# A change to a kernel

A Trainium2 kernel in raw Bass. Each change is traced through the code before it is run; then its result is given, and at the end why.

## The inputs

From the reference program:

~~~python
D_MODEL = 1024
BATCH = 1
SEQ = 512
DEPTH = 2
CHUNK = 64
Q_BLOCK = 128
PLE_DIM = 256
EPS = 1e-6
NEG_INF = -1e30
SGU_WIDTH = 512
SGU_GROUPS = 4
SGU_GROUP_DIM = SGU_WIDTH // SGU_GROUPS
SGU_BLOCK = 128
POOL_WINDOWS = (2, 4, 8, 16)
POOL_WIDTH = 512
POOL_GROUPS = len(POOL_WINDOWS)
POOL_GROUP_DIM = POOL_WIDTH // POOL_GROUPS
MLA_HEADS = 4
MLA_NOPE = 128
MLA_ROPE = 64
MLA_QK = MLA_NOPE + MLA_ROPE
MLA_V = 128
MLA_WIDTH = MLA_HEADS * MLA_V
MLA_Q_RANK = 256
MLA_KV_RANK = 128
ROPE_THETA = 10000.0
SB_HEADS = 4
SB_HEAD_DIM = 128
SB_WIDTH = SB_HEADS * SB_HEAD_DIM
N_BRANCH = 4
IN_SIZES = (SGU_WIDTH, SGU_WIDTH, SGU_WIDTH,
            POOL_WIDTH, POOL_WIDTH,
            MLA_Q_RANK, MLA_KV_RANK, MLA_ROPE, MLA_WIDTH,
            SB_WIDTH, SB_WIDTH, SB_WIDTH, SB_WIDTH,
            N_BRANCH * D_MODEL)
N_IN = sum(IN_SIZES)
kernel_name = 'hybrid_gated_parallel_streaming_block'
~~~

The reference program's inputs, by name, type and shape:

~~~text
x: float32 [1, 512, 1024]
p: float32 [2, 1, 512, 256]
positions: int32 [1, 512]
norm_g: float32 [2, 1024]
w_in: float32 [2, 1024, 9664]
ln_v_g: float32 [2, 512]
ln_v_b: float32 [2, 512]
sgu_w: float32 [2, 4, 128, 128]
sgu_b: float32 [2, 4, 128]
w_a_out: float32 [2, 512, 1024]
pool_w: float32 [2, 4, 128, 128]
pool_scale: float32 [2, 512]
w_b_out: float32 [2, 512, 1024]
cq_norm_g: float32 [2, 256]
w_uq: float32 [2, 256, 768]
ckv_norm_g: float32 [2, 128]
w_ukv: float32 [2, 128, 1024]
q_norm_g: float32 [2, 192]
k_norm_g: float32 [2, 192]
w_c_out: float32 [2, 512, 1024]
w_d_out: float32 [2, 512, 1024]
w_o: float32 [2, 1024, 1024]
w_ple: float32 [2, 256, 1024]
ple_norm_g: float32 [2, 1024]
w_ple_gate: float32 [2, 1024, 1024]
~~~

## The kernel

This version passes the check below. Parts that the changes do not touch are left out, as marked.

~~~python
from contextlib import ExitStack
import numpy as np
import concourse.bass as bass
from concourse import mybir
F32 = mybir.dt.float32
F32R = mybir.dt.float32r
BF16 = mybir.dt.bfloat16
I32 = mybir.dt.int32
U16 = mybir.dt.uint16
ALU = mybir.AluOpType
ACT = mybir.ActivationFunctionType
AXIS_X = mybir.AxisListType.X
P = 128
D_MODEL, SEQ, DEPTH = 1024, 512, 2
KD = D_MODEL // P
TB = SEQ // P
G = 4
PLE = 256
ROPE = 64
HALF = ROPE // 2
QK = P + ROPE
EPS = 1e-6
NEG = -1e30
# ... lines 24 to 28 left out
PAIR = 2
# ... lines 30 to 66 left out
CC, CONSTS = columns(("ident", P), ("ones", P), ("negtri", P), ("neg_i", P), ("mask_c", P), ("mask_d", P),
                     ("keep", 1), ("inv_edge", G * PAD), ("inv_win", G), ("freq", 1))
SM, SMALL = columns(("eps_v", TB), ("root", TB), ("r", TB), ("lat_sum", 2 * TB), ("lat_root", 2 * TB),
                    ("lat_inv", 2 * TB), ("bn", 6 * TB), ("mv", 2 * TB), ("ln_root", TB), ("ln_inv", TB),
# ... lines 71 to 82 stand in the diff
PIECES = ((0, 512), (512, 1024), (1024, TRI))
GROUPS = ((3,), (2, 0), (1,))
TWO_PI = (6.28125, 0.0019350051879882812, 3.019916050561733e-07)
PI_IN = 3.1415925
ROUND = 12582912.0
def after(n):
    assert n >= 0
    return n + 1
# ... lines 91 to 96 left out
def build(nc, x_in, p_in, pos_in, w_in, par_in, rows_in, const_in, out):
    ctx = ExitStack()
    with ctx:
        def sb(name, shape, dt=F32):
            return ctx.enter_context(nc.sbuf_tensor(name, shape, dt))
# ... lines 102 to 104 left out
        WIDE = G * SEQ
# ... lines 106 to 111 left out
        ident = sb("ident", [P, P])
# ... lines 113 to 132 left out
        def plan(start, stop, *items):
            made, o = [], int(start * K)
            for name, shape, dt in items:
                made.append(at(name, o, [P, *shape], dt))
                o += -(-int(np.prod(shape)) * 4 // 32) * 32
            assert o <= stop * K <= ARENA, (items, o)
            return made
        act_hi = at("act_hi", 0, [P, 2 * WIDE], F32R, act_at)
        act_lo = at("act_lo", 2 * WIDE * 4, [P, 2 * WIDE], F32R, act_at)
# ... lines 142 to 158 left out
        lo_1, hi_0, lo_0 = plan(58, 64, *[(n, [SEQ], F32R) for n in ("pool_lo1", "pool_hi0", "pool_lo0")])
        pool_hi, pool_lo = (hi_0, hi_1, hi_2, hi_3), (lo_0, lo_1, lo_2, lo_3)
        (krr,) = plan(83, 84, ("krr", [TB, 2, HALF], F32))
        pos_i, pos_f, freq = plan(22, 23, ("pos_i", [TB], I32), ("pos_f", [TB], F32), ("freq", [G + 1], F32))
        ang, turns, freq_b = plan(22.5, 24, ("ang", [TB, HALF], F32), ("turns", [TB, HALF], F32), ("freq_b", [P], F32))
        (freq_row,) = plan(21.5, 22, ("freq_row", [HALF], F32))
        (c_st,) = plan(16, 20, ("c_st", [CONSTS], F32))
        (merged,) = plan(0, 16, ("merged", [KD, SEQ], F32))
        (mix_t,) = plan(16, 24, ("mix_t", [G, SEQ], F32))
        kn_hi, kn_lo, qn_hi, qn_lo, kr_hi, kr_lo, qr_hi, qr_lo = plan(
# ... lines 169 to 184 stand in the diff
        dq_hi, dq_lo, dk_hi, dk_lo, z_s, sp, s_hi, s_lo = plan(
            40, 72, *[(n, [SEQ], F32R) for n in ("dq_hi", "dq_lo", "dk_hi", "dk_lo")],
            ("z_s", [TRI], F32), ("sp", [TRI], F32), ("s_hi", [SLOTS * P], F32R), ("s_lo", [SLOTS * P], F32R))
        sz_a, sz_d = plan(81, 85, *[(n, [SEQ], F32) for n in ("sz_a", "sz_d")])
        s_half, s_turned = plan(48, 53, ("s_half", [TRI], F32)) + plan(72, 77, ("s_turned", [TRI], F32))
# ... lines 190 to 199 left out
        ps = ctx.enter_context(nc.psum_tensor("ps", [P, 8 * 512], F32))
        def bank(b, n=512):
            return ps[:, b * 512:b * 512 + n]
        def banks(b, n, width):
            return ps[:, b * 512:(b + n) * 512].rearrange("p (b c) -> p b c", b=n)[:, :, 0:width]
        def sem(name):
            return ctx.enter_context(nc.semaphore(name))
        def sems(names):
            return [sem(n) for n in names.split()]
        landed = [sem(f"landed{d}") for d in range(KD)]
        pos_loaded, par_loaded, const_loaded, rows_loaded, p_loaded, out_stored = sems(
            "pos_loaded par_loaded const_loaded rows_loaded p_loaded out_stored")
        first_hi_made, first_lo_made, last_half = sems("first_hi_made first_lo_made last_half")
        raw_loaded = [sem(f"raw_loaded{s}") for s in range(RING)]
        slot_done = [sem(f"slot_done{s}") for s in range(RING)]
        w_hi_made, w_lo_made, mix_lo_made, mix_hi_kept = sems("w_hi_made w_lo_made mix_lo_made mix_hi_kept")
        dve_step, act_step = sems("dve_step act_step")
        ones_made, consts_made, rope_args, rope_sines, freq_made, freq_ready, freq_taken = sems(
            "ones_made consts_made rope_args rope_sines freq_made freq_ready freq_taken")
        hx_hi_made, hx_made, n_squared, n_summed, n_split, n_total, n_root = sems(
            "hx_hi_made hx_made n_squared n_summed n_split n_total n_root")
        gain_diag, gain_ready, gain_taken, h_scaled, h_hi_made, h_made = sems(
            "gain_diag gain_ready gain_taken h_scaled h_hi_made h_made")
        lat_squared, lat_var, lat_root, lat_scaled, lat_taken, lat_ready, lat_hi_made, lat_made = sems(
            "lat_squared lat_var lat_root lat_scaled lat_taken lat_ready lat_hi_made lat_made")
        ln_var, ln_root, ln_taken, vn_hi_made, ln_made, wsum_ready, off_made = sems(
            "ln_var ln_root ln_taken vn_hi_made ln_made wsum_ready off_made")
        bx_copied, trail_made, v_ready, v_hi_made, v_made = sems("bx_copied trail_made v_ready v_hi_made v_made")
        pool_hi_made, pool_made, p_ready, pooled, bz_tanh, b_made, b_hi_made, act_b_made = sems(
            "pool_hi_made pool_made p_ready pooled bz_tanh b_made b_hi_made act_b_made")
        mix_ready, mix_taken, krr_made = sems("mix_ready mix_taken krr_made")
# ... lines 231 to 238 stand in the diff
            "z_ready z_masked z_log past_made a_exp a_halved a_merged a_made a_split od_ready od_gated od_hi_made act_d_made")
        az_tanh, az_taken, a_gated, a_hi_made, act_a_made, dz_tanh, dz_taken = sems(
            "az_tanh az_taken a_gated a_hi_made act_a_made dz_tanh dz_taken")
        g_tanh, y_ready, y_taken, m_done = sems("g_tanh y_ready y_taken m_done")
        x_moved, ple_hx_made, o_squared, o_summed, o_split, o_total, o_root, o_inv, p_split = sems(
            "x_moved ple_hx_made o_squared o_summed o_split o_total o_root o_inv p_split")
        e_ready, e_taken, gate_scaled, gate_tanh, x_made = sems("e_ready e_taken gate_scaled gate_tanh x_made")
# ... lines 246 to 249 left out
        def sm(name, i=None, n=1):
            s = SM[name]
            return small[:, s] if i is None else small[:, s.start + i:s.start + i + n]
# ... lines 253 to 262 left out
        def by_tile(t, a, b):
            return t[:, a:b].bitcast(U16).rearrange("p (t c u) -> p t u c", c=P, u=2)
        def plane_tiles(t, a, b):
            return t[:, a:b].bitcast(U16).rearrange("p (t u c) -> p t u c", u=2, c=P)
        def slot(q, k=0):
            return (3 * q + k) * P
        def queries_of(t, kb):
# ... lines 270 to 276 stand in the diff
        def tile(t, i, n=SEQ):
            return t[:, i * n:(i + 1) * n]
# ... lines 279 to 336 left out
        def _(sync):
# ... lines 338 to 343 left out
            def turn(lp, first):
                for b in range(first, first + 3):
                    sync.wait_ge(t_split, after(lp * 6 + b))
# ... lines 347 to 354 stand in the diff
            def load_x(d):
                sync.dma_start(tile(x, d), x_in[:, d * SEQ:(d + 1) * SEQ]).then_inc(landed[d], 16)
# ... lines 357 to 373 left out
            for l in range(DEPTH):
                for name in ORDER:
# ... lines 376 to 381 left out
                    if name == "wo0":
                        sync.wait_ge(act_a_made, after(l * G + G - 1))
# ... lines 384 to 389 stand in the diff
                    if l or not (name.startswith("lat") or name == "av0"):
                        load(l, name)
# ... lines 392 to 431 left out
        def _(pe):
# ... lines 433 to 436 left out
            def mm3(o, a_hi, a_lo, b_hi, b_lo, first=True, last=True, skip=False):
                pe.matmul(o, a_hi, b_hi, start=first, stop=False, skip_group_check=skip)
                pe.matmul(o, a_hi, b_lo, start=False, stop=False, skip_group_check=skip)
                return pe.matmul(o, a_lo, b_hi, start=False, stop=last, skip_group_check=skip)
            def project(l, name, b):
                w_hi, w_lo = chunk(l, name)
                for k in range(KD):
                    last = mm3(bank(b), w_hi[:, k, :], w_lo[:, k, :], tile(h_hi, k), tile(h_lo, k), k == 0,
                               k == KD - 1)
                last.then_inc(done(l, name), 1)
            def project_rows(l, name, i, hi, lo, b, n=SEQ, rope_frequencies=False, taken=None):
# ... lines 448 to 450 left out
                for u in range(2):
                    k = 2 * i + u
                    if rope_frequencies and u:
                        pe.wait_ge(freq_made, after(0))
                        pe.wait_ge(lat_taken, after(0))
                        pe.transpose(ps[:, FREQ_AT:FREQ_AT + P], freq_b[:], ident[:]).then_inc(freq_ready, 1)
# ... lines 457 to 467 left out
            def first_rows(c):
# ... lines 469 to 471 left out
                for u in range(2):
                    k = 2 * c + u
                    at_ = [slice(k * SEQ + t * P, k * SEQ + (t + 1) * P) for t in range(TB)]
# ... lines 475 to 579 left out
            def gate_b(l, d, b, before, n):
                pe.wait_ge(before, after(n))
                project(l, f"gb{d}", b)
            def branch_b(l, d, b, before, n):
                pe.wait_ge(before, after(n))
                if d % 2 == 0:
                    chunk(l, f"yb{d // 2}")
                s = number(l, f"yb{d // 2}") % RING
                for k in range(G):
                    if d == 0:
                        pe.wait_ge(act_b_made, after(l * G + k))
                    last = mm3(bank(b), w_hi_t[s][:, d % 2 * G + k, :], w_lo_t[s][:, d % 2 * G + k, :],
                               tile(act_hi, k), tile(act_lo, k), k == 0, k == G - 1)
                last.then_inc(done(l, f"yb{d // 2}") if d % 2 else yb_ready, 1)
            def scores(n):
# ... lines 595 to 600 left out
                for b in (3, 2, 0, 1):
                    keys = (b + 1) * P
                    for q, k in ((qr_hi, kr_hi), (qr_hi, kr_lo), (qr_lo, kr_hi)):
                        for h in range(PAIR):
                            s = 3 * h * 512 + ROW_AT[b]
                            at_ = slice(h * ROPE, (h + 1) * ROPE)
                            last = pe.matmul(ps[:, s:s + keys], q[at_, b * P:keys], k[at_, 0:keys], start=False,
# ... lines 608 to 630 stand in the diff
                w_hi, w_lo = chunk(l, f"kq{p}")
                q_hi = w_hi[:].rearrange("p k c -> p (k c)")
                q_lo = w_lo[:].rearrange("p k c -> p (k c)")
                k_at = slice(2 * PAIR * QK, 2 * PAIR * QK + PAIR * P)
# ... lines 635 to 640 stand in the diff
                               t % 2 == 0, True, True)
                last.then_inc(k_ready, 1)
# ... lines 643 to 653 stand in the diff
                                   q_hi[:, c], q_lo[:, c], k == 0, k == 1)
                last.then_inc(done(l, f"kq{p}"), 1)
                if p == 0:
# ... lines 657 to 663 stand in the diff
                gate_b(l, d + 2, 6, gb_tanh, l * KD + d + 1 - p)
                branch_b(l, d + 2, 7, yb_taken, l * KD + d + 1 - p)
                if p:
                    pe.wait_ge(yb_taken, after(l * KD + d + 1))
# ... lines 668 to 682 stand in the diff
                for b in (3, 2, 0, 1):
                    s, keys = ROW_AT[b], (b + 1) * P
                    last = mm3(ps[:, s:s + keys], tile(dq_hi, b, P), tile(dq_lo, b, P), dk_hi[:, 0:keys],
# ... lines 686 to 700 left out
            def branch(l, name, first, hi, lo, at_, b, signal):
                s = number(l, name) % RING
                for k in range(G):
                    c = slice((at_ + k) * SEQ, (at_ + k + 1) * SEQ)
                    last = mm3(bank(b), w_hi_t[s][:, first + k, :], w_lo_t[s][:, first + k, :], hi[:, c], lo[:, c],
                               k == 0, k == G - 1)
# ... lines 707 to 718 stand in the diff
                    n = n0 + head
                    stick_scores(n)
                    pe.wait_ge(dz_taken if head else act_c_made, after(n - 1 if head else n0 + 3))
                    project(l, f"az{head}", 7)
# ... lines 723 to 770 left out
            def tail(l):
                n0 = l * KD
                pe.wait_ge(m_done, after(n0 + 6))
# ... lines 774 to 779 left out
                pe.wait_ge(m_done, after(n0 + 7))
                out_product(l, "wo0", 0, KD - 1, w0).then_inc(done(l, "wo0"), 1)
                out_product(l, "wo1", 1, KD - 1, w1).then_inc(done(l, "wo1"), 1)
                for d in range(2, KD):
                    if d >= 4:
                        pe.wait_ge(x_moved, after(n0 + d - 4))
# ... lines 786 to 830 left out
        def _(act):
            made = [0]
            def weights_up_to(l, name, ahead=0):
                stop = min(number(l, name) + ahead + 1, DEPTH * CHUNKS)
                for c in range(made[0], stop):
                    s, n = c % RING, width(ORDER[c % CHUNKS])
                    act.wait_ge(raw_loaded[s], loaded_at[c])
                    act.activation(w_hi_t[s][:, 0:n, :], w_raw_t[s][:, 0:n, :], ACT.Copy).then_inc(w_hi_made, 1)
                made[0] = max(made[0], stop)
# ... lines 840 to 860 left out
            def front(l):
# ... lines 862 to 923 left out
                def bz(g, b):
                    act.wait_ge(*end_of(l, f"bz{g}"))
                    act.activation(tile(sz_b, g), bank(b), ACT.Tanh, scale=0.5).then_inc(bz_tanh, 1)
# ... lines 927 to 929 left out
                for t in range(TB):
                    act.wait_ge(v_ready, after(l * TB + t))
                    act.activation(by_head(act_hi[:, WIDE:2 * WIDE], t), bank(t).rearrange("p (h c) -> p h c", h=G),
                                   ACT.Copy).then_inc(v_hi_made, 1)
                bz(1, 4)
                weights_up_to(l, "mix")
                for g in reversed(range(G)):
# ... lines 937 to 940 left out
                    act.activation(tile(pooled_t, g), bank(POOL_BANKS[g]), ACT.Copy, scale=sm("pool_gain", g)).then_inc(
                        pooled, 1)
                def b_high(g):
                    act.wait_ge(b_made, after(l * G + g))
                    act.activation(tile(act_hi, g), bank(BZ_BANKS[g]), ACT.Copy).then_inc(b_hi_made, 1)
# ... lines 946 to 961 left out
            def keys_squared(l, p):
                kb = K_BANK[p]
                act.wait_ge(k_ready, after(l * 2 + p))
                for b in range(2):
                    act.activation(k_sq[:, 2 * b:2 * b + 2].rearrange("p t h c -> p (t h c)"), bank(kb + b),
                                   ACT.Square).then_inc(k_squared, 1)
                act.activation(sm("root", 0), eps[:], ACT.Sqrt)
            def keys_root(l, p):
                weights_up_to(l, f"kq{p}", 2)
                act.wait_ge(k_var, after(l * 2 + p))
                act.activation(sm("qk_root", 8, 8), sm("qk_sum", 8, 8), ACT.Sqrt, bias=eps[:], scale=1.0 / QK).then_inc(
                    k_root, 1)
            def queries_squared(l, p):
                weights_up_to(l, f"kq{p}", 3)
                act.wait_ge(*end_of(l, f"kq{p}"))
# ... lines 977 to 979 left out
            def gate_b(l, d, b):
                act.wait_ge(*end_of(l, f"gb{d}"))
                if l or d > 1:
                    act.wait_ge(yb_taken, after(l * KD + d - 2))
                act.activation(th_b[:, d % 2, :], bank(b), ACT.Tanh, scale=0.5).then_inc(gb_tanh, 1)
            def exponentials(n, h):
                sc = 3 * h * 512
                for k, blocks in enumerate(GROUPS):
# ... lines 988 to 1007 stand in the diff
            def pair_c(l, p):
                d, head, n, lp = 4 * p, PAIR * p, l * G + PAIR * p, l * 2 + p
                kq, kb, fill = f"kq{p}", K_BANK[p], 10 - K_BANK[p]
# ... lines 1011 to 1017 stand in the diff
                for t in range(TB):
                    last = act.activation(q_tok[:, :, t, :], bank(t, PAIR * QK).rearrange("p (h c) -> p h c", h=PAIR)[:, :, 0:P],
# ... lines 1020 to 1027 stand in the diff
                act.wait_ge(q_taken, after(lp))
                split(3)
                split(4)
                act.wait_ge(q_rotated, after(lp))
                split(5)
                gate_b(l, d, fill)
                gate_b(l, d + 1, kb)
                def high(b, o, gain):
                    act.activation(o, flat_tok(b), ACT.Copy, scale=col(l, gain) if gain else 1.0).then_inc(t_hi_made, 1)
                for b, (o, gain) in enumerate(((kn_hi[:, 0], "kn"), (kn_hi[:, 1], "kn"), (kr_hi[:], None),
                                               (qn_hi[:, 0], "qn"))):
                    if b == 3:
                        weights_up_to(l, kq, 5)
# ... lines 1041 to 1047 stand in the diff
                weights_up_to(l, kq, 6)
# ... lines 1049 to 1065 stand in the diff
                weights_up_to(l, f"dk{head}", 3)
            def weights_turned(n, u):
                act.wait_ge(a_merged, after(n * 2 + u))
                for q in ((3,), (2, 0, 1))[u]:
                    o, i, m = slot(q), ROW_AT[q], (q + 1) * P
                    act.activation(s_hi[:, o:o + m], sp[:, i:i + m], ACT.Copy).then_inc(a_made, 1)
            def gate(l, name, i, b):
# ... lines 1073 to 1075 left out
                act.activation(th[:, i % 4, :], bank(b), ACT.Tanh, scale=0.5).then_inc(g_tanh, 1)
                weights_up_to(l, name, 3)
            def heads_d(l):
                for i in range(4):
                    act.wait_ge(*end_of(l, f"dv{i}"))
                    if i == 3:
                        for t in range(TB):
# ... lines 1083 to 1088 stand in the diff
                act.wait_ge(*end_of(l, "au0"))
                weights_up_to(l, "au0", 3)
                for head in range(G):
                    n = l * G + head
                    magnitudes, exps = [], []
                    for k, (a, b) in enumerate(PIECES):
                        act.wait_ge(z_masked, after(n * 3 + k))
                        act.activation(z_s[:, a:b], ps[:, a:b], ACT.Abs).then_inc(act_step, 1)
                        magnitudes.append(own.next())
                    for (a, b), k in zip(PIECES, magnitudes):
                        act.wait_ge(act_step, k)
                        act.activation(z_s[:, a:b], z_s[:, a:b], ACT.Exp, scale=-1.0).then_inc(act_step, 1)
# ... lines 1101 to 1107 left out
                    act.activation(sz_a[:], bank(7), ACT.Tanh, scale=0.5).then_inc(az_tanh, 1)
                    weights_up_to(l, f"az{head}", 3)
                    for k, (a, b) in enumerate(PIECES):
                        act.wait_ge(past_made, after(n * 3 + k))
                        act.activation(sp[:, a:b], sp[:, a:b], ACT.Exp).then_inc(a_exp, 1)
                        act.wait_ge(a_exp, after(n * 3 + k))
                        act.activation(plane_tiles(s_half, a, b), by_tile(sp, a, b), ACT.Copy).then_inc(a_halved, 1)
# ... lines 1115 to 1121 left out
                    act.activation(tile(act_hi, head), bank(6), ACT.Copy).then_inc(a_hi_made, 1)
# ... lines 1123 to 1130 left out
                    act.activation(sz_d[:], bank(7), ACT.Tanh, scale=0.5).then_inc(dz_tanh, 1)
# ... lines 1132 to 1136 left out
                    act.activation(tile(d_hi, head), bank(3), ACT.Copy).then_inc(od_hi_made, 1)
# ... lines 1138 to 1154 left out
            def tail(l):
                n0 = l * KD
                for d in range(KD):
                    act.wait_ge(x_moved, after(n0 + d))
                    if l or d > 1:
                        act.wait_ge(o_summed, after(n0 + d - 2))
# ... lines 1161 to 1198 left out
        def _(dve):
# ... lines 1200 to 1203 left out
            def low(o, src, hi_part):
                return dve.tensor_tensor(o, src, hi_part.bitcast(F32), ALU.subtract)
# ... lines 1206 to 1221 left out
                dve.tensor_copy(ident[:], c_st[:, CC["ident"]])
# ... lines 1223 to 1262 left out
            def front(l):
# ... lines 1264 to 1388 left out
                def b_low(g):
                    dve.wait_ge(b_hi_made, after(l * G + g))
                    low(tile(act_lo, g), bank(BZ_BANKS[g]), tile(act_hi, g)).then_inc(act_b_made, 1)
                pool_split(1)
                pool_split(0)
                for t in range(TB):
                    dve.wait_ge(v_hi_made, after(l * TB + t))
                    low(by_head(act_lo[:, WIDE:2 * WIDE], t), bank(t).rearrange("p (h c) -> p h c", h=G),
                        by_head(act_hi[:, WIDE:2 * WIDE], t)).then_inc(v_made, 1)
# ... lines 1398 to 1417 left out
                for g in range(G):
# ... lines 1419 to 1422 left out
                    dve.scalar_tensor_tensor(mix_t[:, g, :].rearrange("p (t s) -> p t s", t=TB),
                                             bank(g).rearrange("p (t s) -> p t s", t=TB), sm("ln_col", g),
                                             over(mix_off[:, g, :], [P, TB, P], 1), ALU.mult, ALU.add).then_inc(
# ... lines 1426 to 1431 left out
            def branch_b(l, d, b):
                dve.wait_ge(gb_tanh, after(l * KD + d))
                if d % 2:
                    dve.wait_ge(*end_of(l, f"yb{d // 2}"))
                else:
                    dve.wait_ge(yb_ready, after(l * (KD // 2) + d // 2))
                dve.scalar_tensor_tensor(merged[:, d, :], th_b[:, d % 2, :], 1.0, bank(b), ALU.add, ALU.mult).then_inc(
                    yb_taken, 1)
            def maxima(n, h):
                sc = 3 * h * 512
                for k, blocks in enumerate(GROUPS):
                    dve.wait_ge(s_ready, after((n - h) * 3 + 2 * k + h))
                    for b in blocks:
                        o = sc + ROW_AT[b] + b * P + P // 2
                        last = dve.memset(ps[0:P // 2, o:o + P // 2], NEG)
                    settle(last)
                    for b in blocks:
                        s = sc + ROW_AT[b]
                        settle(dve.tensor_reduce(sm("top", h * TB + b), ps[:, s:s + (b + 1) * P], AXIS_X, ALU.max))
                        last = dve.tensor_tensor(sm("bias", h * TB + b), sm("top", h * TB + b),
                                                 sm("neg_rq", b * PAIR + h), ALU.mult)
                    last.then_inc(s_max, 1)
            def probabilities(n, h):
                for k, blocks in enumerate(GROUPS):
                    dve.wait_ge(exp_made, after(n * 3 + k))
# ... lines 1457 to 1477 stand in the diff
                lp = l * 2 + p
                dve.wait_ge(k_squared, after(lp * 2 + 1))
                settle(dve.tensor_reduce(sm("qk_sum", 8, 8), k_sq[:].rearrange("p t h c -> p (t h) c"), AXIS_X, ALU.add))
                pairs = [P, TB, PAIR]
                dve.tensor_tensor(sm("qk_sum", 8, 8).rearrange("p (t h) -> p t h", h=PAIR),
                                  sm("qk_sum", 8, 8).rearrange("p (t h) -> p t h", h=PAIR),
                                  over(sm("kr_sum"), pairs, 2), ALU.add).then_inc(k_var, 1)
            def keys_scaled(l, p):
                lp, kb = l * 2 + p, K_BANK[p]
                dve.wait_ge(k_root, after(lp))
# ... lines 1488 to 1498 left out
            def pair_c(l, p):
                d, head, n, lp = 4 * p, PAIR * p, l * G + PAIR * p, l * 2 + p
                kb, fill = K_BANK[p], 10 - K_BANK[p]
# ... lines 1502 to 1512 stand in the diff
                cos = q_cos[:].rearrange("p t a c -> p t (a c)")
                dve.tensor_tensor(q_rot[:].rearrange("p t h a c -> p t h (a c)"), q, over(cos, wide, 2), ALU.mult)
                dve.tensor_tensor(q_swap[:, :, :, 1, :], q[:, :, :, 0:HALF], over(q_sin[:, :, 0, :], half, 2), ALU.mult)
                settle(dve.tensor_tensor(q_swap[:, :, :, 0, :], q[:, :, :, HALF:ROPE], over(q_sin[:, :, 1, :], half, 2),
# ... lines 1517 to 1523 stand in the diff
                                  (kr_lo[:], kr_hi[:], None), (qn_lo[:, 0], qn_hi[:, 0], "qn"),
                                  (qn_lo[:, 1], qn_hi[:, 1], "qn"), (qr_lo[:], qr_hi[:], None))[b]
                    dve.wait_ge(t_hi_made, after(lp * 6 + b))
                    (gained_low(o, flat_tok(b), col(l, gain), h) if gain else low(o, flat_tok(b), h)).then_inc(t_made, 1)
# ... lines 1528 to 1531 left out
                dve.wait_ge(q_root, after(lp))
# ... lines 1533 to 1539 left out
                branch_b(l, d + 1, kb + 1)
                turned_low(3)
                turned_low(4)
                turned_low(5)
# ... lines 1544 to 1571 stand in the diff
                        dv_made, 1)
                query_d(l, 0)
                key_d(l * G)
                for head in range(G):
# ... lines 1576 to 1583 left out
                    for k, (a, b) in enumerate(PIECES):
                        dve.wait_ge(z_log, after(n * 3 + k))
                        settle(dve.scalar_tensor_tensor(sp[:, a:b], ps[:, a:b], 0.0, z_s[:, a:b], ALU.max, ALU.add))
                        for q in GROUPS[k]:
                            back = slice(ROW_AT[q] + (q + 1) * P - 1, ROW_AT[q] - 1 if ROW_AT[q] else None, -1)
# ... lines 1589 to 1591 left out
                        dve.tensor_tensor(sp[:, a:b], ps[:, a:b], past[:, a:b], ALU.subtract).then_inc(past_made, 1)
                    dve.wait_ge(az_tanh, after(n))
                    dve.scalar_tensor_tensor(sz_a[:], sz_a[:], 1.0, bank(7), ALU.add, ALU.mult).then_inc(az_taken, 1)
# ... lines 1595 to 1601 left out
                    low(tile(act_lo, head), bank(6), tile(act_hi, head)).then_inc(act_a_made, 1)
# ... lines 1603 to 1611 left out
                    dve.scalar_tensor_tensor(sz_d[:], sz_d[:], 1.0, bank(7), ALU.add, ALU.mult).then_inc(dz_taken, 1)
# ... lines 1613 to 1616 left out
                    low(tile(d_lo, head), bank(3), tile(d_hi, head)).then_inc(act_d_made, 1)
            def merge(l):
                t0, y0 = l * 3 * KD, l * 3 * (KD // 2)
                def gated(o, i, b):
                    dve.wait_ge(g_tanh, after(t0 + i))
                    dve.scalar_tensor_tensor(o, th[:, i % 4, :], 1.0, bank(b), ALU.add, ALU.mult).then_inc(y_taken, 1)
                    dve.wait_ge(y_taken, after(t0 + i))
                dve.wait_ge(act_d_made, after(l * G + G - 1))
                for i in range(KD // 2):
                    at_ = [MERGE_BANKS[(12 * i + u) % 8] for u in range(12)]
# ... lines 1627 to 1644 left out
            def tail(l):
                n0 = l * KD
# ... lines 1647 to 1750 left out
def constants():
# ... lines 1752 to 1756 left out
    parts = dict(
        ident=(row == col), ones=np.ones((P, P)), negtri=-1.0 * (row >= col), neg_i=NEG * (row == col),
# ... lines 1759 to 1792 left out
~~~

## The check

Each version is built for the chip and then run in the instruction-level simulator with its race detector on. The run must end, and the outputs must be finite and agree with the reference within bounds. A version can fail by a data race, a semaphore race, a deadlock, NaN or inf, wrong values, a read of memory that it has not written, or a refusal by the build. The simulator fills memory that was never written with NaN and refuses most reads of bytes that still belong to an earlier tile.

## Change 1, to the kernel above

~~~diff
--- before.py
+++ after.py
@@ -71,12 +71,12 @@
                     ("kr_sum", TB), ("qk_sum", 16), ("qk_root", 16), ("qk_inv", 16), ("rq", 8), ("neg_rq", 8),
                     ("top", 8), ("bias", 8), ("total", 8), ("inv_total", 8), ("pool_gain", G), ("ln_col", 2 * G))
 ROW_AT = {3: 0, 2: 512, 0: 896, 1: 1024}
-COL_AT = {0: 0, 1: 512, 3: 896, 2: 1024}
 TRI = 1280
-SLOTS = 14
+SLOTS = 13
+TURNS_C = {"kq1": (0, 0), "yb2": (0, 1), "dv0": (1, 0), "dv2": (1, 1)}
 TURNS_D = {"az1": (0, 0), "dq2": (0, 1), "az2": (1, 0), "dq3": (1, 1), "az3": (2, 0), "gc0": (2, 1), "ga0": (3, 0),
            "gd0": (3, 1)}
-HALVES_D = ((0, 512), (512, TRI))
+PARTS = ((0, 512), (512, TRI))
 BZ_BANKS, K_BANK, POOL_BANKS = (7, 4, 6, 5), (6, 4), (1, 0, 6, 5)
 MERGE_BANKS = (4, 5, 6, 0, 1, 2, 3, 7)
 FREQ_AT = 2 * 512
@@ -169,16 +169,20 @@
             36, 60, *[(n, [PAIR, SEQ], F32R) for n in ("kn_hi", "kn_lo", "qn_hi", "qn_lo")],
             *[(n, [SEQ], F32R) for n in ("kr_hi", "kr_lo", "qr_hi", "qr_lo")])
         (k_sq,) = plan(36, 40, ("k_sq", [TB, PAIR, P], F32))
-        (q_sq,) = plan(44, 50, ("q_sq", [TB, PAIR, QK], F32))
-        k_tok, q_tok, k_rot, q_rot = plan(
-            60, 72, ("k_tok", [PAIR, TB, P], F32), ("q_tok", [PAIR, TB, P], F32),
-            ("k_rot", [TB, PAIR, 2, HALF], F32), ("q_rot", [TB, PAIR, 2, HALF], F32))
+        (q_sq,) = plan(42.5, 48.5, ("q_sq", [TB, PAIR, QK], F32))
+        k_tok, k_rot, q_tok, q_rot = plan(
+            62, 74, ("k_tok", [PAIR, TB, P], F32), ("k_rot", [TB, PAIR, 2, HALF], F32),
+            ("q_tok", [PAIR, TB, P], F32), ("q_rot", [TB, PAIR, 2, HALF], F32))
         k_half, k_turned, q_half, q_turned, kr_half, kr_turned, qr_half, qr_turned = plan(
             36, 60, *[(n, [PAIR, SEQ], F32) for n in ("k_half", "k_turned", "q_half", "q_turned")],
             *[(n, [SEQ], F32) for n in ("kr_half", "kr_turned", "qr_half", "qr_turned")])
-        prob, pt_hi, pt_lo, sz_c, th_b, tmp = plan(
-            60, 83, ("prob", [TRI], F32), ("pt_hi", [TRI], F32R), ("pt_lo", [TRI], F32R), ("sz_c", [SEQ], F32),
-            ("th_b", [2, SEQ], F32), ("tmp", [SEQ], F32))
+        pt_hi, pt_lo = [0, 0], [0, 0]
+        pt_hi[0], pt_lo[0], pt_hi[1], pt_lo[1], prob_0, prob_1, sz_c, th_b = plan(
+            36, 81, *[(f"{n}{h}", [SLOTS * P], F32R) for h in range(PAIR) for n in ("pt_hi", "pt_lo")],
+            ("prob_0", [TRI], F32), ("prob_1", [TRI], F32), ("sz_c", [2, SEQ], F32), ("th_b", [2, SEQ], F32))
+        prob = (prob_0, prob_1)
+        p_half = plan(36, 41, ("p_half0", [TRI], F32)) + plan(49, 54, ("p_half1", [TRI], F32))
+        p_turned = plan(42.5, 47.5, ("p_turned0", [TRI], F32)) + plan(55.5, 60.5, ("p_turned1", [TRI], F32))
         (q_swap,) = plan(81, 83, ("q_swap", [TB, PAIR, 2, HALF], F32))
         (k_swap,) = plan(13, 14, ("k_swap", [TB, 2, HALF], F32))
         d_hi, d_lo = plan(24, 40, ("d_hi", [WIDE], F32R), ("d_lo", [WIDE], F32R))
@@ -231,8 +235,8 @@
         k_ready, k_squared, k_var, k_root, k_made, q_squared, q_taken, q_var, q_root, q_rotated = sems(
             "k_ready k_squared k_var k_root k_made q_squared q_taken q_var q_root q_rotated")
         t_split, t_merged, t_hi_made, t_made = sems("t_split t_merged t_hi_made t_made")
-        s_ready, s_max, exp_made, p_made, pt_ready, pt_hi_made, pt_made, oc_ready, oc_gated, oc_hi_made, act_c_made = sems(
-            "s_ready s_max exp_made p_made pt_ready pt_hi_made pt_made oc_ready oc_gated oc_hi_made act_c_made")
+        s_ready, s_max, exp_made, p_made, p_halved, pt_merged, pt_hi_made, pt_made, oc_ready, oc_gated, oc_hi_made, act_c_made = sems(
+            "s_ready s_max exp_made p_made p_halved pt_merged pt_hi_made pt_made oc_ready oc_gated oc_hi_made act_c_made")
         gb_tanh, yb_ready, yb_taken, cz_tanh, cz_taken = sems("gb_tanh yb_ready yb_taken cz_tanh cz_taken")
         dv_hi_made, dv_made, dq_made, dk_hi_made, dk_made = sems("dv_hi_made dv_made dq_made dk_hi_made dk_made")
         z_ready, z_masked, z_log, past_made, a_exp, a_halved, a_merged, a_made, a_split, od_ready, od_gated, od_hi_made, act_d_made = sems(
@@ -270,7 +274,10 @@
             o, n = slot(kb, kb), TB - kb
             if n == 1:
                 return t[:, o:o + P]
-            return t[:, o:o + 3 * P * n].rearrange("p (q c) -> p q c", q=n)[:, :, 0:P]
+            back = max(0, o + 3 * P * n - SLOTS * P)
+            return t[:, o - back:o - back + 3 * P * n].rearrange("p (q c) -> p q c", q=n)[:, :, back:back + P]
+        def turned_at(b, lp):
+            return 16 + 16 * after(lp * 2 if b < 2 * PAIR else lp)
         def flat_tok(b):
             t = TURNED[b][0]
             return t.rearrange("p t h a c -> p (t h a c)") if b in (2, 5) else t.rearrange("p t c -> p (t c)")
@@ -347,8 +354,13 @@
                     _, half, turned = TURNED[b]
                     sync.dma_start_transpose(turned.bitcast(U16).rearrange("p (j s) -> p j s", j=2 * TB),
                                              half.bitcast(U16)).then_inc(landed[b], 16)
+            def turn_p(n, h):
+                for u, (a, b) in enumerate(PARTS):
+                    sync.wait_ge(p_halved, after(n * 2 + u))
+                    sync.dma_start_transpose(p_turned[h][:, a:b].bitcast(U16).rearrange("p (j s) -> p j s", s=P),
+                                             p_half[h][:, a:b].bitcast(U16)).then_inc(landed[2 * h + u], 16)
             def turn_d(n, u):
-                a, b = HALVES_D[u]
+                a, b = PARTS[u]
                 sync.wait_ge(a_halved, after(n * 3 + 2 * u))
                 sync.dma_start_transpose(s_turned[:, a:b].bitcast(U16).rearrange("p (j s) -> p j s", s=P),
                                          s_half[:, a:b].bitcast(U16)).then_inc(landed[6 + u], 16)
@@ -384,6 +396,9 @@
                         sync.dma_start(p_raw[:], p_in[l]).then_inc(p_loaded, 16)
                     if name in ("yb1", "gb3", "yb3", "gb7"):
                         turn(l * 2 + (name in ("yb3", "gb7")), 0 if name.startswith("yb") else 3)
+                    if name in TURNS_C:
+                        p, h = TURNS_C[name]
+                        turn_p(l * G + PAIR * p + h, h)
                     if name in TURNS_D:
                         head, u = TURNS_D[name]
                         turn_d(l * G + head, u)
@@ -608,23 +623,17 @@
                                              stop=q is qr_lo, skip_group_check=True)
                             if q is qr_lo and b != 2:
                                 last.then_inc(s_ready, 1)
-            def to_keys(n, h):
-                sc = 3 * h * 512
-                pe.wait_ge(p_made, after(n))
-                for kb in (0, 1, 3, 2):
-                    for qb in range(kb, TB):
-                        o = sc + COL_AT[kb] + (qb - kb) * P
-                        i = ROW_AT[qb] + kb * P
-                        last = pe.transpose(ps[:, o:o + P], prob[:, i:i + P], ident[:])
-                last.then_inc(pt_ready, 1)
             def attend(n, head, b):
+                pe.wait_ge(cz_taken, after(n))
                 pe.wait_ge(pt_made, after(n))
-                at_ = (G + head) * SEQ
+                at_, h = (G + head) * SEQ, head % PAIR
                 for kb in range(TB):
-                    c = slice(COL_AT[kb], COL_AT[kb] + SEQ - kb * P)
                     v = slice(at_ + kb * P, at_ + (kb + 1) * P)
-                    last = mm3(ps[:, b * 512 + kb * P:(b + 1) * 512], act_hi[:, v], act_lo[:, v], pt_hi[:, c], pt_lo[:, c],
-                               kb == 0, kb == TB - 1)
+                    o = ps[:, b * 512 + kb * P:(b + 1) * 512]
+                    if kb < TB - 1:
+                        o = o.rearrange("p (q c) -> p q c", c=P)
+                    last = mm3(o, act_hi[:, v], act_lo[:, v], queries_of(pt_hi[h], kb), queries_of(pt_lo[h], kb), kb == 0,
+                               kb == TB - 1)
                 last.then_inc(oc_ready, 1)
             def pair_c(l, p):
                 d, head, n, lp = 4 * p, PAIR * p, l * G + PAIR * p, l * 2 + p
@@ -635,6 +644,8 @@
                 kb, fill = K_BANK[p], 10 - K_BANK[p]
                 if p == 0:
                     pe.wait_ge(act_b_made, after(l * G + 2))
+                else:
+                    pe.wait_ge(exp_made, after(n * 3 - 1))
                 for t in range(TB):
                     o = ps[:, kb * 512 + t * PAIR * P:kb * 512 + (t + 1) * PAIR * P]
                     last = mm3(o, tile(ckvn_hi, t, P), tile(ckvn_lo, t, P), q_hi[:, k_at], q_lo[:, k_at],
@@ -643,11 +654,6 @@
                 for t in range(TB):
                     if p == 0:
                         pe.wait_ge(mix_taken, after(l * G + t))
-                    else:
-                        if t == 0:
-                            pe.wait_ge(act_c_made, after(n - 2))
-                        if t == 1:
-                            pe.wait_ge(cz_taken, after(n - 1))
                     for k in range(2):
                         c = slice(k * PAIR * QK, (k + 1) * PAIR * QK)
                         last = mm3(bank(t, PAIR * QK), cqn_hi[:, k, t * P:(t + 1) * P], cqn_lo[:, k, t * P:(t + 1) * P],
@@ -657,7 +663,8 @@
                     gate_b(l, d, fill, mix_taken, l * G + 3)
                     branch_b(l, d, fill + 1, act_b_made, l * G + 3)
                 else:
-                    gate_b(l, d, fill, cz_taken, n - 2)
+                    attend(n - 1, head - 1, 7)
+                    gate_b(l, d, fill, act_c_made, n - 2)
                     branch_b(l, d, fill + 1, act_c_made, n - 1)
                 gate_b(l, d + 1, kb, k_made, lp)
                 branch_b(l, d + 1, kb + 1, k_made, lp)
@@ -668,15 +675,12 @@
                 pe.wait_ge(t_made, after(lp * 6 + 5))
                 scores(n)
                 gate_b(l, d + 3, 6, gb_tanh, l * KD + d + 2)
-                to_keys(n, 0)
                 branch_b(l, d + 3, 7, yb_taken, l * KD + d + 2)
-                attend(n, head, 0)
                 pe.wait_ge(gb_tanh, after(l * KD + d + 3))
                 project(l, f"cz{head}", 6)
-                to_keys(n + 1, 1)
-                project(l, f"cz{head + 1}", 1)
                 pe.wait_ge(yb_taken, after(l * KD + d + 3))
-                attend(n + 1, head + 1, 7)
+                project(l, f"cz{head + 1}", 7)
+                attend(n, head, 6)
             def stick_scores(n):
                 pe.wait_ge(dq_made, after(n))
                 pe.wait_ge(dk_made, after(n))
@@ -707,12 +711,14 @@
                 last.then_inc(signal, 1)
             def heads_d(l):
                 n0 = l * G
-                pe.wait_ge(act_c_made, after(n0 + 2))
-                pe.wait_ge(cz_taken, after(n0 + 3))
+                pe.wait_ge(exp_made, after(n0 * 3 + 11))
                 for i in range(4):
                     project_rows(l, f"dv{i}", i, h_hi, h_lo, 0)
+                    if i == 0:
+                        attend(n0 + 3, 3, 7)
                 project(l, "dq0", 4)
                 project(l, "dk0", 5)
+                pe.wait_ge(act_c_made, after(n0 + 2))
                 project(l, "au0", 6)
                 pe.wait_ge(dv_made, after(l * TB + 3))
                 for head in range(G):
@@ -988,20 +994,24 @@
                     act.wait_ge(s_max, after(n * 3 + k))
                     for b in blocks:
                         s = slice(ROW_AT[b], ROW_AT[b] + (b + 1) * P)
-                        last = act.activation(prob[:, s], ps[:, sc + s.start:sc + s.stop], ACT.Exp,
+                        last = act.activation(prob[h][:, s], ps[:, sc + s.start:sc + s.stop], ACT.Exp,
                                               bias=sm("bias", h * TB + b), scale=sm("rq", b * PAIR + h),
                                               accum_out=sm("total", h * TB + b))
                     last.then_inc(exp_made, 1)
+            def half_p(n, h, u):
+                a, b = PARTS[u]
+                act.wait_ge(p_made, after(n * 3 + 2 * u))
+                act.activation(plane_tiles(p_half[h], a, b), by_tile(prob[h], a, b), ACT.Copy).then_inc(p_halved, 1)
             def keys_high(n, h):
-                act.wait_ge(pt_ready, after(n))
-                sc = 3 * h * 512
-                for a, b in PIECES:
-                    act.activation(pt_hi[:, a:b], ps[:, sc + a:sc + b], ACT.Copy).then_inc(pt_hi_made, 1)
+                act.wait_ge(pt_merged, after(n * 2 + 1))
+                for q in (3, 2, 0, 1):
+                    o, i, m = slot(q), ROW_AT[q], (q + 1) * P
+                    act.activation(pt_hi[h][:, o:o + m], prob[h][:, i:i + m], ACT.Copy).then_inc(pt_hi_made, 1)
             def gate_c(l, head, b):
                 act.wait_ge(*end_of(l, f"cz{head}"))
-                if l or head:
-                    act.wait_ge(act_c_made, after(l * G + head - 1))
-                act.activation(sz_c[:], bank(b), ACT.Tanh, scale=0.5).then_inc(cz_tanh, 1)
+                if l or head > 1:
+                    act.wait_ge(act_c_made, after(l * G + head - 2))
+                act.activation(sz_c[:, head % PAIR, :], bank(b), ACT.Tanh, scale=0.5).then_inc(cz_tanh, 1)
             def out_high(n, head, b):
                 act.wait_ge(oc_gated, after(n))
                 act.activation(tile(act_hi, G + head), bank(b), ACT.Copy).then_inc(oc_hi_made, 1)
@@ -1011,7 +1021,6 @@
                 def split(b):
                     act.activation(planes(TURNED[b][1]), halves(flat_tok(b)), ACT.Copy).then_inc(t_split, 1)
                 if p:
-                    keys_squared(l, p)
                     keys_root(l, p)
                     queries_squared(l, p)
                 act.wait_ge(krr_made, after(l))
@@ -1020,8 +1029,11 @@
                                           ACT.Copy)
                 last.then_inc(q_taken, 1)
                 act.wait_ge(k_made, after(lp))
-                for b in range(3):
-                    split(b)
+                split(0)
+                split(1)
+                if p:
+                    out_high(n - 1, head - 1, 7)
+                split(2)
                 weights_up_to(l, kq, 4)
                 act.wait_ge(q_var, after(lp))
                 act.activation(sm("qk_root", 0, 8), sm("qk_sum", 0, 8), ACT.Sqrt, bias=eps[:], scale=1.0 / QK).then_inc(q_root, 1)
@@ -1041,7 +1053,7 @@
                     act.wait_ge(t_merged, after(lp * 4 + b))
                     high(b, o, gain)
                 for b, (o, gain) in ((4, (qn_hi[:, 1], "qn")), (5, (qr_hi[:], None))):
-                    act.wait_ge(landed[b], 16 + 16 * after(lp))
+                    act.wait_ge(landed[b], turned_at(b, lp))
                     act.activation(halves(flat_tok(b)), planes(TURNED[b][2]), ACT.Copy).then_inc(act_step, 1)
                     act.wait_ge(act_step, own.next())
                     high(b, o, gain)
@@ -1049,17 +1061,23 @@
                 gate_b(l, d + 2, 6)
                 weights_up_to(l, kq, 7)
                 exponentials(n, 0)
+                half_p(n, 0, 0)
                 weights_up_to(l, kq, 8)
+                half_p(n, 0, 1)
                 gate_b(l, d + 3, 6)
+                exponentials(n + 1, 1)
+                half_p(n + 1, 1, 0)
+                half_p(n + 1, 1, 1)
                 keys_high(n, 0)
-                exponentials(n + 1, 1)
                 gate_c(l, head, 6)
-                out_high(n, head, 0)
+                weights_up_to(l, kq, 9)
+                gate_c(l, head + 1, 7)
                 keys_high(n + 1, 1)
                 weights_up_to(l, kq, 10)
-                gate_c(l, head + 1, 1)
+                if p == 0:
+                    keys_squared(l, 1)
+                out_high(n, head, 6)
                 weights_up_to(l, kq, 11)
-                out_high(n + 1, head + 1, 7)
             def key_d(l, head):
                 act.wait_ge(*end_of(l, f"dk{head}"))
                 act.activation(dk_hi[:], bank(5), ACT.Copy).then_inc(dk_hi_made, 1)
@@ -1083,6 +1101,8 @@
                             act.activation(by_head(d_hi[:], t), bank(t).rearrange("p (h c) -> p h c", h=G),
                                            ACT.Copy).then_inc(dv_hi_made, 1)
                     weights_up_to(l, f"dv{i}", 3)
+                    if i == 0:
+                        out_high(l * G + 3, 3, 7)
                 act.wait_ge(*end_of(l, "dq0"))
                 weights_up_to(l, "dq0", 3)
                 key_d(l, 0)
@@ -1457,21 +1477,28 @@
                     for b in blocks:
                         s = slice(ROW_AT[b], ROW_AT[b] + (b + 1) * P)
                         settle(dve.reciprocal(sm("inv_total", h * TB + b), sm("total", h * TB + b)))
-                        last = dve.tensor_scalar(prob[:, s], prob[:, s], sm("inv_total", h * TB + b), None, ALU.mult)
-                last.then_inc(p_made, 1)
+                        last = dve.tensor_scalar(prob[h][:, s], prob[h][:, s], sm("inv_total", h * TB + b), None, ALU.mult)
+                    last.then_inc(p_made, 1)
+            def merge_p(h, lp):
+                for u, (a, b) in enumerate(PARTS):
+                    dve.wait_ge(landed[2 * h + u], 16 + 16 * after(lp * 2 + 1))
+                    dve.tensor_copy(by_tile(prob[h], a, b), plane_tiles(p_turned[h], a, b)).then_inc(pt_merged, 1)
             def keys_low(n, h):
-                sc = 3 * h * 512
-                for k, (a, b) in enumerate(PIECES):
-                    dve.wait_ge(pt_hi_made, after(n * 3 + k))
-                    last = low(pt_lo[:, a:b], ps[:, sc + a:sc + b], pt_hi[:, a:b])
+                for k, q in enumerate((3, 2, 0, 1)):
+                    o, i, m = slot(q), ROW_AT[q], (q + 1) * P
+                    dve.wait_ge(pt_hi_made, after(n * TB + k))
+                    last = low(pt_lo[h][:, o:o + m], prob[h][:, i:i + m], pt_hi[h][:, o:o + m])
                 last.then_inc(pt_made, 1)
             def gate_c(n, b):
                 dve.wait_ge(cz_tanh, after(n))
-                dve.scalar_tensor_tensor(sz_c[:], sz_c[:], 1.0, bank(b), ALU.add, ALU.mult).then_inc(cz_taken, 1)
+                dve.scalar_tensor_tensor(sz_c[:, n % PAIR, :], sz_c[:, n % PAIR, :], 1.0, bank(b), ALU.add,
+                                         ALU.mult).then_inc(cz_taken, 1)
+            def out_gated(n, b):
                 dve.wait_ge(cz_taken, after(n))
-            def branch_c(n, head, b):
                 dve.wait_ge(oc_ready, after(n))
-                dve.scalar_tensor_tensor(bank(b), bank(b), 0.5, sz_c[:], ALU.mult, ALU.mult).then_inc(oc_gated, 1)
+                dve.scalar_tensor_tensor(bank(b), bank(b), 0.5, sz_c[:, n % PAIR, :], ALU.mult, ALU.mult).then_inc(
+                    oc_gated, 1)
+            def out_low(n, head, b):
                 dve.wait_ge(oc_hi_made, after(n))
                 low(tile(act_lo, G + head), bank(b), tile(act_hi, G + head)).then_inc(act_c_made, 1)
             def keys_summed(l, p):
@@ -1502,11 +1529,14 @@
                 if p:
                     keys_summed(l, p)
                     keys_scaled(l, p)
+                    out_gated(n - 1, 7)
                 for u in range(2):
                     dve.wait_ge(q_squared, after(lp * TB + 2 * u + 1))
                     last = dve.tensor_reduce(sm("qk_sum", 4 * u, 4),
                                              q_sq[:, 2 * u:2 * u + 2].rearrange("p t h c -> p (t h) c"), AXIS_X, ALU.add)
                 last.then_inc(q_var, 1)
+                if p:
+                    out_low(n - 1, head - 1, 7)
                 dve.wait_ge(q_taken, after(lp))
                 wide, half = [P, TB, PAIR, ROPE], [P, TB, PAIR, HALF]
                 q = banks(0, TB, PAIR * QK).rearrange("p t (h c) -> p t h c", h=PAIR)[:, :, :, P:QK]
@@ -1517,7 +1547,7 @@
                                          ALU.mult))
                 dve.tensor_tensor(q_rot[:], q_rot[:], q_swap[:], ALU.add).then_inc(q_rotated, 1)
                 def merge_halves(b):
-                    dve.wait_ge(landed[b], 16 + 16 * after(lp))
+                    dve.wait_ge(landed[b], turned_at(b, lp))
                     dve.tensor_copy(halves(flat_tok(b)), planes(TURNED[b][2])).then_inc(t_merged, 1)
                 def turned_low(b):
                     o, h, gain = ((kn_lo[:, 0], kn_hi[:, 0], "kn"), (kn_lo[:, 1], kn_hi[:, 1], "kn"),
@@ -1544,28 +1574,31 @@
                 branch_b(l, d + 2, 7)
                 maxima(n, 0)
                 probabilities(n, 0)
+                maxima(n + 1, 1)
+                probabilities(n + 1, 1)
+                branch_b(l, d + 3, 7)
+                merge_p(0, lp)
                 keys_low(n, 0)
-                maxima(n + 1, 1)
-                branch_b(l, d + 3, 7)
-                probabilities(n + 1, 1)
                 gate_c(n, 6)
-                branch_c(n, head, 0)
+                merge_p(1, lp)
+                gate_c(n + 1, 7)
                 keys_low(n + 1, 1)
-                gate_c(n + 1, 1)
-                branch_c(n + 1, head + 1, 7)
-                dve.wait_ge(act_c_made, after(n + 1))
+                out_gated(n, 6)
+                out_low(n, head, 6)
             def query_d(l, head):
                 dve.wait_ge(*end_of(l, f"dq{head}"))
                 settle(dve.tensor_scalar(dq_hi[:], bank(4), Q_SCALE_D, None, ALU.mult))
                 gained_low(dq_lo[:], bank(4), Q_SCALE_D, dq_hi[:]).then_inc(dq_made, 1)
             def merge_weights(n, u):
-                a, b = HALVES_D[u]
+                a, b = PARTS[u]
                 dve.wait_ge(landed[6 + u], 16 + 16 * after(n))
                 dve.tensor_copy(by_tile(sp, a, b), plane_tiles(s_turned, a, b)).then_inc(a_merged, 1)
             def key_d(n):
                 dve.wait_ge(dk_hi_made, after(n))
                 low(dk_lo[:], bank(5), dk_hi[:]).then_inc(dk_made, 1)
             def heads_d(l):
+                out_gated(l * G + 3, 7)
+                out_low(l * G + 3, 3, 7)
                 for t in range(TB):
                     dve.wait_ge(dv_hi_made, after(l * TB + t))
                     low(by_head(d_lo[:], t), bank(t).rearrange("p (h c) -> p h c", h=G), by_head(d_hi[:], t)).then_inc(
~~~

### Trace

1. Hunks, in order.
- Constants: `COL_AT` gone, `SLOTS` 14 to 13, `TURNS_C` added, `HALVES_D` renamed `PARTS`.
- Layout: `q_sq` moves from 44 to 42.5; the tok/rot tiles move to 62-74; `pt_hi`, `pt_lo`, `prob` and `sz_c` are doubled; `p_half` and `p_turned` are added.
- Semaphores: `pt_ready` goes, `p_halved` and `pt_merged` come.
- Helpers: `queries_of` gets `back`; `turned_at` is new.
- SP: `turn_p` on `landed[0..3]`, called at kq1, yb2, dv0 and dv2.
- PE: `to_keys` removed. `attend` reads slot tiles into bank 6 or 7, and the odd head is deferred into the next pair or `heads_d`. Waits change.
- ACT: `half_p`, a new `keys_high`, two-entry `sz_c`, an early `keys_squared(l, 1)`, `out_high` moved.
- DVE: `p_made` per group, `merge_p`, `keys_low`, `out_gated` and `out_low` split, `turned_at` in the merges.

2. Slots. `slot(q)` is 3qP: q=0 takes slot 0, q=1 takes 3-4, q=2 takes 6-8, q=3 takes 9-12, so 13 slots are enough. `queries_of`: kb=0 gives 0, 3, 6, 9. kb=1 starts at 4 with n=3, ends at 13, and gives 4, 7, 10. kb=2 starts at 8 with n=2, so the end would be 14 and `back` is P; the slice is 7..13 and columns P:2P give 8 and 11. kb=3 is slot 12. All are written by `keys_high`, and the output shapes (q, c) match. `s_hi` in branch D uses the same slots.

3. Space, in units of the plan. `plan(36, 81)`: 13·128·4 is 6656 bytes, 6.5 each. pt_hi0 36-42.5, pt_lo0 42.5-49, pt_hi1 49-55.5, pt_lo1 55.5-62, prob_0 62-67, prob_1 67-72, sz_c 72-76, th_b 76-80. This fits under 81. tok tiles: k_tok 62-66, k_rot 66-68, q_tok 68-72, q_rot 72-74.

4. Does `p_half`/`p_turned` overwrite score operands too early? kn_hi 36-40, kn_lo 40-44, qn_hi 44-48, qn_lo 48-52, kr_hi 52-54, kr_lo 54-56, qr_hi 56-58, qr_lo 58-60. Head 0's copies lie in 36-41 and 42.5-47.5, only kn and qn bytes. The first `s_ready` comes from the rope loop; the nope products are in left-out lines that appear to precede it. Head 1 touches kr and qr bytes, but `half_p(n + 1, 1, 0)` follows all of `exponentials(n + 1, 1)`, which waits the last `s_max`, hence the last score. Head 1 is ordered.

5. Counts. `p_made` now rises 3 per head; `half_p` waits for index 3n, then 3n+2, matching part 0 = row block 3 and part 1 = the rest. `p_halved` is 2 per head and SP waits n·2+u. `pt_merged` is 2 per head; `keys_high` waits n·2+1. `pt_hi_made` is 4 per head and DVE waits n·TB+k. For `landed[0..3]` each pair adds one turn and one `turn_p`: thresholds 16+16·(2lp+1) and 16+16·(2lp+2). `landed[4]` and `landed[5]` add one per pair, and `turned_at` picks `lp` for b≥4. These agree.

6. PSUM. Head 1's scores fill banks 3-5. For pair 1, k products go to banks 4, 5 after `exp_made` reaches 3n; DVE's reads precede those exps through `s_max`. Queries go to banks 0-3 under the same wait. `attend(n, head, 6)` waits `cz_taken`, so gate data in bank 6 has been consumed. The deferred head uses bank 7 after its own `cz_taken`; `branch_b` into bank 7 waits `act_c_made` of n-1, `gate_b` into 6 waits that of n-2. Bank reuse closes.

7. Deferred head against pair 1's writes. pt_hi1/pt_lo1 (49-62) are read by `attend(n - 1, ...)`. ACT issues `split(0)` and `split(1)` to k_half 36-40, which is pt_hi0, already read because `k_ready` follows `attend(n, head, 6)` on PE. `split(2)` to kr_half 52-54 stands after `out_high(n - 1, ...)`, whose `oc_gated` wait implies the attend ended. q_tok over prob_1 follows `k_var`, which DVE raises after `keys_low`. Ordered.

8. Now the moved `q_sq`. Size is 4·2·192·4 = 6144 bytes, so it spans 42.5-48.5. The `plan(36, 60)` of halves gives k_half 36-40, k_turned 40-44, q_half 44-48, q_turned 48-52. Formerly `q_sq` began at 44, clear of k_turned; now its first token block (42.5-44) lies inside k_turned[:, 1] (42-44). Who writes k_turned[:, 1], and after what? SP's `turn` does: `sync.wait_ge(t_split, after(lp * 6 + b))` with b=1, then `dma_start_transpose`.

9. Is that DMA behind DVE's read of `q_sq`? In pair 1 DVE runs `keys_scaled` (raising `k_made`), `out_gated(n - 1, 7)`, waiting `oc_ready`, and only then the two `tensor_reduce` over `q_sq`, ending in `q_var`. ACT waits `k_made`, then runs `split(0)`, `split(1)`; its `act.wait_ge(q_var, after(lp))` comes later, after `split(2)` and `weights_up_to(l, kq, 4)`. So `t_split` index 1 is reached with no dependence on `q_var`. `q_squared` and `q_taken` are raised by ACT and tell it nothing of DVE's progress. Pair 0 has the same chain, with `q_var` again after the splits.

10. Can SP be held elsewhere? `turn(..., 0)` is called at yb1/yb3 before that chunk's load. Prior loads wait on freed ring slots, by lines left out. The look-ahead of 3 in `weights_up_to(l, kq, 3)`, placed before `end_of(kq)`, suggests at least four slots; the load just before would then wait at most for kq to end, which is PE work preceding `q_var`. Only after gb4 does PE pass `act_c_made` of n-1, which follows DVE's reductions. An unseen wait in lines 376-381 cannot be ruled out, but none printed orders it. `q_half` at 44-48 is safe, because splits 3 and 4 follow the `q_var` wait; the 42.5-44 part is not.

11. Remaining: in `heads_d`, `out_low` precedes `query_d` on DVE and `out_high` precedes `key_d` on ACT, so dq/dk writes at 40-48 come after the last attend. Transposes all issue from SP, so the one-stream rule the Trainium skill gives in its DMA page, that transposes from two streams corrupt each other, is kept. No waiting cycle appears: `attend` of head 3 stands after dv0, and `turn_p` at dv0 and dv2 needs only earlier ACT work.

12. Weighing. Slots, counts, banks and deferred reads hold. The one open access pair is SP's transpose into k_turned[:, 1] against DVE's reduction of `q_sq` token block 0, a write after read with no semaphore path. It is met in the first pair of layer 0 and again in every pair. The forecast is a data race.

Verdict before the run: it fails with a data race (chance of passing: 17 in 100).

### Result

The version failed with a data race.

~~~text
RaceCondition: Single-core race (core 0)
WRITE(k_turned_118) without proper synchronization with prior op READ(q_sq_112) which is DVE instruction #163, but this WRITE is only synchronized with DVE instructions through #161. The current op is SDMA packets on HWDGE queue of SP (qSPDynamicHW) engines 0,1,2,3,4,5,6,7,8,9,10,11,12,13,14,15 (#74 on engine 0).
Prior Instruction I-10461 : DVE TensorReduce wait:S[q_squared]>=2 out=[dt.float32@small_set+80:[[188, 128], [1, 4]]] in=[dt.float32@q_sq_112_set:[[1536, 128], [192, 4], [1, 192]]] op=AluOpType.add axis=AxisListType.X 
Current Instruction I-268 :  SP DmaTransposeAnt wait:S[t_split]>=2 out=[dt.uint16@k_turned_118_set+1024:[[2048, 128], [128, 8], [1, 128]]] in=[dt.uint16@k_half_117_set+1024:[[2048, 128], [1, 1024]]] tile_src_rows=16 tile_src_cols=128  update:S[landed1]+=16
~~~

## Trying a fix

Steps 8 and 9 found it: `DmaTransposeAnt` into `k_turned` at +1024 waits only for `t_split` >= 2, while DVE #163 reads `q_sq`, moved to 42.5. A repair can put `q_var` before `split(1)`; moving `q_sq` back to 44 would reach 50, into `pt_hi[1]`.

~~~diff
--- before.py
+++ after.py
@@ -1031,4 +1031,5 @@
                 act.wait_ge(k_made, after(lp))
                 split(0)
+                act.wait_ge(q_var, after(lp))
                 split(1)
                 if p:
@@ -1036,5 +1037,4 @@
                 split(2)
                 weights_up_to(l, kq, 4)
-                act.wait_ge(q_var, after(lp))
                 act.activation(sm("qk_root", 0, 8), sm("qk_sum", 0, 8), ACT.Sqrt, bias=eps[:], scale=1.0 / QK).then_inc(q_root, 1)
                 act.wait_ge(q_taken, after(lp))
~~~

The increment of `split(1)` now follows both reductions of `q_sq`, so SP's second transpose does too; the first writes only 40-42. DVE reaches `q_var` after `out_gated` and before `out_low`, and needs neither `split(1)` nor `out_high`, so no waiting cycle appears. Counts and space stay. The risk is a second race in the rearranged space or in left-out lines that this first failure hid. Chance of passing: 77 in 100.

The patched version passed the check.

The run confirms that ordering `split(1)` behind `q_var` removes the reported race and leaves no failure in the simulator; the patched version was not run on a chip. The patch cures the fault. It gives up overlap: `split(1)`, `split(2)`, `weights_up_to(l, kq, 4)` and, in the second pair, `out_high` now follow DVE's reductions. A wait on `q_var` in SP's `turn` before tile 1's transpose could spare ACT's splits that order.

## Why change 1 failed

The deciding rule, from the message and the code, is that a DMA issued by one engine needs, for its write, a semaphore path behind another engine's earlier read of the same bytes. Before the change `q_sq` at 44-50 missed `k_turned`; of the half and turned tiles of `plan(36, 60)` it met only `q_half` and `q_turned`, written from splits 3 and 4. A chip could be harmed: the Trainium skill's overview calls unsynchronised access to the same memory a real hazard, and a DMA landing first would corrupt the sums (not run).

The trace in hindsight. The forecast was right. Step 9 decided it, on the overlap that step 8 had placed. The result settles the doubt of step 10: no unseen wait on SP orders the transpose behind the reduction, at least in pair 0 of layer 0, where the counts of the two waits place it. The patched version passed with one wait of ACT moved, so the run showed no second fault behind this one. Step 12's "again in every pair" stays not run. Step 4 rested on left-out score lines ("appear to precede it"), step 10 on left-out load waits, and step 9 took from left-out lines that `keys_scaled` raises `k_made`.

To carry over. When a scratch buffer is shifted inside an overlaid arena, recompute in bytes which neighbours it now meets. For each one that a DMA or another engine writes, find the semaphore path that carries the scratch's last read to that writer.
